# A change to a kernel

A Trainium2 kernel in raw Bass. Each change is traced through the code before it is run; then its result is given, and at the end why.

## The inputs

From the reference program:

~~~python
D_MODEL = 2048
BATCH = 1
SEQ = 256
DEPTH = 1
DEC_BATCH = 8
DEC_SEQ = 4
PAST_LEN = 2048
PAGE_SIZE = 128
MIX_WIDTH = D_MODEL
GLA_WIDTH = MIX_WIDTH // 2
GLA_HEADS = 4
GLA_DV = GLA_WIDTH // GLA_HEADS
GLA_DK = GLA_DV // 2
GLA_GATE_RANK = 16
GLA_TAU = 16.0
GLA_CHUNK = 16
MOBA_WIDTH = MIX_WIDTH - GLA_WIDTH
MOBA_HEADS = 8
MOBA_DH = MOBA_WIDTH // MOBA_HEADS
MOBA_BLOCK = 256
MOBA_TOPK = 3
MOBA_QBLOCK = 16
PEER_HEADS = 8
PEER_NKEYS = 128
PEER_EXPERTS = PEER_NKEYS * PEER_NKEYS
PEER_TOPK = 16
PEER_QDIM = 128
PEER_TOKEN_BLOCK = 128
PLE_DIM = 256
RMS_EPS = 1e-6
IN_WIDTHS = (GLA_HEADS * GLA_DK, GLA_HEADS * GLA_DK, GLA_WIDTH, GLA_WIDTH, GLA_GATE_RANK,
             MOBA_WIDTH, MOBA_WIDTH, MOBA_WIDTH)
IN_TOTAL = sum(IN_WIDTHS)
kernel_name = 'hymba_gla_moba_peer_decode_step'
_drawn_inputs = setup_inputs
def setup_inputs(seed: int = 0) -> dict:
    key = jax.random.key(seed)
    ks = jax.random.split(key, 24)
    n_pages = PAST_LEN // PAGE_SIZE
    n_used = DEC_BATCH * n_pages
    n_phys = n_used + (n_used + 3) // 4
    D = D_MODEL
    gla_k = GLA_HEADS * GLA_DK
    def nrm(k, shape, s=1.0):
        return s * jax.random.normal(k, shape, jnp.float32)
    return {
        'x_prompt': nrm(ks[0], (BATCH, SEQ, D)),
        'x_sample': nrm(ks[1], (DEC_BATCH, DEC_SEQ, D)),
        'cache_k': nrm(ks[2], (DEPTH, n_phys, PAGE_SIZE, MOBA_HEADS, MOBA_DH)),
        'cache_v': nrm(ks[3], (DEPTH, n_phys, PAGE_SIZE, MOBA_HEADS, MOBA_DH)),
        'state_gla': nrm(ks[4], (DEPTH, DEC_BATCH, GLA_HEADS, GLA_DK, GLA_DV)),
        'page_table': jax.random.permutation(ks[5], n_phys)[:n_used].reshape(DEC_BATCH, n_pages).astype(jnp.int32),
        'p_prompt': nrm(ks[6], (DEPTH, BATCH, SEQ, PLE_DIM)),
        'p_sample': nrm(ks[7], (DEPTH, DEC_BATCH, DEC_SEQ, PLE_DIM)),
        'g_mix': 1.0 + nrm(ks[8], (DEPTH, D), 0.1),
        'w_in': nrm(ks[9], (DEPTH, D, IN_TOTAL), D ** -0.5),
        'w_gate_up': nrm(ks[10], (DEPTH, GLA_GATE_RANK, gla_k), GLA_GATE_RANK ** -0.5),
        'b_gate': nrm(ks[11], (DEPTH, gla_k), 0.1),
        'g_gla_out': 1.0 + nrm(ks[12], (DEPTH, GLA_DV), 0.1),
        'w_out': nrm(ks[13], (DEPTH, MIX_WIDTH, D), MIX_WIDTH ** -0.5),
        'g_ffn': 1.0 + nrm(ks[14], (DEPTH, D), 0.1),
        'w_peer_q': nrm(ks[15], (DEPTH, D, PEER_HEADS * PEER_QDIM), D ** -0.5),
        'peer_sub_keys': nrm(ks[16], (DEPTH, PEER_HEADS, 2, PEER_NKEYS, PEER_QDIM // 2), (PEER_QDIM // 2) ** -0.5),
        'peer_u': nrm(ks[17], (DEPTH, PEER_EXPERTS, D), D ** -0.5),
        'peer_v': nrm(ks[18], (DEPTH, PEER_EXPERTS, D), PEER_HEADS ** -0.5),
        'w_ple_gate': nrm(ks[19], (DEPTH, D, D), D ** -0.5),
        'w_ple_proj': nrm(ks[20], (DEPTH, PLE_DIM, D), PLE_DIM ** -0.5),
        'g_final': 1.0 + nrm(ks[21], (D,), 0.1),
    }
def setup_inputs(seed=0):
    import zlib
    import numpy as np
    out = dict(_drawn_inputs(seed))
    spreads = {}
    factors = {}
    for name, (base, spread) in spreads.items():
        noise = np.random.default_rng([zlib.crc32(name.encode()), seed]).standard_normal(out[name].shape)
        drawn = base * np.exp(spread * noise) if base else spread * noise
        out[name] = __import__('jax').numpy.asarray(drawn.astype(out[name].dtype))
    for name, factor in factors.items():
        out[name] = (out[name] * factor).astype(out[name].dtype)
    return out
~~~

## The kernel

This version passes the check below. Parts that the changes do not touch are left out, as marked.

~~~python
from contextlib import ExitStack
import numpy as np
import concourse.bass as bass
from concourse import mybir
F32 = mybir.dt.float32
I32 = mybir.dt.int32
U32 = mybir.dt.uint32
ALU = mybir.AluOpType
ACT = mybir.ActivationFunctionType
AX = mybir.AxisListType
P = 128
D = 2048
KT = D // P
T = 256
DB, TQ = 8, 4
TS = DB * TQ
N = T + TS
PAST, PAGE = 2048, 128
NPG = PAST // PAGE
NBLK = PAST // 256
GH, GDK, GDV = 4, 128, 256
MH, DH = 8, 128
RANK = 16
PH, PK, PKEYS = 8, 16, 128
NEXP = PKEYS * PKEYS
HK = PH * PK
PLE = 256
EPS = 1e-6
NEG = -1e30
LOW = -3e38
SCALE = float(DH) ** -0.5
QG, KG, RG, VG, VM, QM, KM = 0, 4, 8, 16, 24, 32, 40
OT = VG
NIN = 48
NMO = 24
GT3 = (NIN - NMO) // DB
NOUT, NPQ, NPLE = 16, 8, 16
SLOTS = 4
WT = KT * P
WS = WT + KT * RANK
UNITS = 8
NU = 2 * P + TS
LAG = 20
UR, VR = 7, 5
EVEN = 2 * P - LAG
ROWS_AFTER = (0, 0, 0, 0, 0, 0, 0, 0, 3, 3, 3, 3, 3, 3, 3, 3)
GATE_ORDER = (3, 7, 11, 15, 14, 0, 1, 2, 4, 5, 6, 8, 9, 10, 12, 13)
TRANSIENT = 5
EMB_AT = (176, 184, 192, 200, 208, 244, 248, 252, 254)
LEVELS = (1, 2, 3, 4, 5, 6, 7)
NCONST = 12
class Link:
    def __init__(self, eng, sem):
        self.eng, self.sem, self.n, self.turn, self.per = eng, sem, 0, None, 0
    def count(self):
        return self.n if self.turn is None else self.turn * self.per + self.n
    def __call__(self, ins):
        self.n += 1
        ins.then_inc(self.sem, 1)
        self.eng.wait_ge(self.sem, self.count())
    def enter(self, turn, per):
        self.turn, self.per, self.first = turn, per, self.n
    def leave(self, turns):
        assert self.n - self.first == self.per, (self.n - self.first, self.per)
        self.n = self.first + turns * self.per
        self.turn = None
def program(nc, A, O):
    ctx = ExitStack()
    with ctx:
        def sb(name, shape, dt=F32):
            return ctx.enter_context(nc.sbuf_tensor(name, shape, dt))
        def sem(name):
            return ctx.enter_context(nc.semaphore(name))
        xT = sb("xT", [P, KT, N])
        aT = sb("aT", [P, KT, N])
        wring = sb("wring", [P, SLOTS, WS])
        big = sb("big", [P, 28160])
        ident = sb("ident", [P, P])
        ones = sb("ones", [P, P])
        masks = sb("masks", [P, len(LEVELS), P])
        subk = sb("subk", [P, PH, PKEYS])
        states = sb("states", [P, 3, GH * GDV])
        rstd = sb("rstd", [P, N])
        gmix = sb("gmix", [P, KT])
        gffn = sb("gffn", [P, KT])
        gfin = sb("gfin", [P, KT])
        ggla = sb("ggla", [P, 2])
        bgate = sb("bgate", [P, GH])
        pages = sb("pages", [1, DB * NPG], I32)
        small = sb("small", [P, 64])
        ebend = sb("ebend", [P, GH, DB])
        qe = sb("qe", [P, GH, TS])
        tokb = sb("tokb", [TS, DB])
        fold = sb("fold", [P, TS])
        proj = big[:, 0:NIN * N].rearrange("p (j n) -> p j n", n=N)
        vnat = big[:, NIN * N:NIN * N + 3 * D].rearrange("p (t c) -> p t c", c=D)
        kring = big[:, NIN * N + 3 * D:NIN * N + 3 * D + 8 * 1024].rearrange("p (g h k) -> p g h k", g=8, h=MH)
        vring = ([wring[:, SLOTS - 1, j * 1024:(j + 1) * 1024] for j in range(2)] + [states[:, j, :] for j in (1, 2)] +
                 [vnat[:, t, 0:1024] for t in range(3)] + [subk[:, :, :].rearrange("p h k -> p (h k)")])
        flatx = xT[:, :, :].rearrange("p k n -> p (k n)")
        flata = aT[:, :, :].rearrange("p k n -> p (k n)")
        chunk = [r[:, i * GH * N:(i + 1) * GH * N].rearrange("p (h n) -> p h n", n=N)
                 for r in (flatx, flata) for i in range(4)]
        cumb, dist_e, eq, ek, qs, ks = chunk[0:6]
        osq = flatx[:, 0:8 * N].rearrange("p (j n) -> p j n", n=N)
        st = states[:, :, :].rearrange("p s c -> p (s c)")
        gatt, gatt_s, gatt_top = st[:, 0:1024], st[0:TS, 1024:1152], st[:, 1152:1664]
        gtmp, gtmp_s = st[:, 1664:2688], st[0:TS, 2688:2816]
        gsp = st[:, 1024:2048]
        pdist = flata[:, 2304:2688]
        pbias = [flata[:, 2688 + i * 384:3072 + i * 384] for i in range(2)]
        pprob = [flata[:, 3456 + i * 384:3840 + i * 384] for i in range(2)]
        kflat = big[:, NIN * N + 3 * D:NIN * N + 3 * D + 8 * 1024]
        gstate = [kflat[:, i * 1024:(i + 1) * 1024] for i in range(2)]
        vb = [kflat[0:TS, (2 + i) * 1024:(3 + i) * 1024] for i in range(2)]
        kend = kflat[:, 4096:4096 + 3 * 512].rearrange("p (t c) -> p t c", c=512)
        kendT = kflat[:, 5632:5632 + GH * N].rearrange("p (h n) -> p h n", n=N)
        pprobT = [kflat[:, 6784 + i * 384:7168 + i * 384] for i in range(2)]
        late = flatx[:, GH * N:]
        sbias, sprob, sprobT, so = (late[:, a:b] for a, b in ((0, 512), (512, 1024), (1024, 1536), (1536, 2560)))
        sown = late[0:TS, 2560:2560 + DB * TS].rearrange("p (b k) -> p b k", k=TS)
        sownp, sownT = late[0:TS, 2816:2848], late[0:TS, 2848:2880]
        rows = late[:, 2880:3072]
        rowpair = [rows[:, i * TS:(i + 1) * TS] for i in range(2)]
        rowof = [rows[:, (2 + i) * TS:(3 + i) * TS] for i in range(4)]
        torows = late[0:TS, 3072:3072 + 3 * P]
# ... lines 127 to 187 left out
        passing = [late0, st[:, 0:D], late1]
        homes = [passing[p % 3] for p in range(8)] + [uring[(NU - UR + i) % UR] for i in range(UR)] + [cnat[:, 2, :]]
        again = [vring2[(NU - VR + i) % VR] for i in range(VR)]
        assert len(homes) == KT and len(again) == TRANSIENT
        home_of = {j: (again + homes[TRANSIENT:])[p] for p, j in enumerate(GATE_ORDER)}
# ... lines 193 to 207 left out
        ps = ctx.enter_context(nc.psum_tensor("ps", [P, 8, 512], F32))
        epsc = small[:, 20:21]
        def sems(text):
            return [sem(n) for n in text.split()]
# ... lines 212 to 241 left out
        u_in = [sem(f"u_in{k}") for k in range(UR)]
        vt_in = [sem(f"vt_in{k}") for k in range(VR)]
        top_done, exp_done, late_idx, u_read, gelu_done, coef_done = sems("top_done exp_done late_idx u_read gelu_done coef_done")
        diag_set, pe_units, yn_out, yt_mm, yt_out = sems("diag_set pe_units yn_out yt_mm yt_out")
# ... lines 246 to 255 left out
        HS_OUT, HST_MM, HST_OUT, GATES_MM, GATES_OUT, HS_NEW, HS_SQ, SS_MM, SS_OUT, YS_READY = range(1, 11)
        block = ctx.enter_context(nc.Block())
        TT = [(0, P), (P, P), (T, TS)]
        NG = NPG // 4
        W_OUT, W_PQ = NMO // SLOTS, (NMO + NOUT) // SLOTS
        n_pages = A["kT"].shape[0]
        tile_of = lambda j: min(j // P, 2)
        turns = NU // UNITS
        heads = 2 * PH
        tops = [0, 1]
        for i in range(1, heads):
            tops += [i + 1] * (i + 1 < heads) + [heads + i - 1] * (i <= PH)
        exps = []
        for i in range(heads):
            exps += [i] + [heads + i - 2] * (2 <= i <= PH + 1)
        def then_plain(eng):
            eng.sem_inc(waits_over, 1)
        @block.sync
        def _(sp):
# ... lines 275 to 281 left out
            def weights(turn, width, src, first):
                for k in range(SLOTS):
                    sp.wait_ge(w_slots_free, (turn + first) * SLOTS + k + 1)
                    sp.dma_start(wring[:, k, 0:width], src[bass.ds(turn * SLOTS + k, 1), :, :]
                                 .rearrange("a p w -> p (a w)")).then_inc(w_in[k], 16)
            def k_pages(b, *groups):
                for g in groups:
                    sp.wait_ge(k_free, b * NG + g + 1)
                    for pg in range(4):
                        page = sp.value_load(pages[0:1, bass.ds(b * NPG + g * 4 + pg, 1)], min_val=0, max_val=n_pages - 1)
                        sp.dma_start(kring[:, (g % 2) * 4 + pg, :, :].rearrange("p h k -> p (h k)"),
                                     A["kT"][bass.ds(page, 1), :, :].rearrange("a p c -> p (a c)")).then_inc(k_in[g % 2], 16)
            def v_pages(b, *pairs):
                for g in pairs:
                    sp.wait_ge(v_free, b * 2 * NG + g + 1)
                    for pg in range(2):
                        page = sp.value_load(pages[0:1, bass.ds(b * NPG + g * 2 + pg, 1)], min_val=0, max_val=n_pages - 1)
                        sp.dma_start(vring[(g % 4) * 2 + pg],
                                     A["v"][bass.ds(page, 1), :, :].rearrange("a p c -> p (a c)")).then_inc(v_in[g % 4], 16)
            def gla_weights(b, j):
                sp.wait_ge(gproj_free, b * GT3 + j + 1)
                sp.dma_start(wring[:, j, 0:WT], A["w_in"][bass.ds(b * GT3 + j, 1), :, :]
                             .rearrange("a p w -> p (a w)")).then_inc(gproj_in[j], 16)
# ... lines 305 to 366 left out
                    sp.wait_ge(gs_out, 1)
                    sp.dma_start(O["s_prompt"], gsp).then_inc(kv_stored, 16)
            sp.dma_start(pleT, A["pleT"]).then_inc(ple_in, 16)
            sp.wait_ge(top_done, tops.index(heads + PH - 1) + 1)
            for k in range(2):
                sp.dma_start(pnat[k], A["w_pp"][:, k, :]).then_inc(ple_in, 16)
            sp.dma_start(gfins, A["g_fins"]).then_inc(ple_in, 16)
            sp.dma_start(alike2, A["alike"]).then_inc(ple_in, 16)
            for p in range(NPLE):
                if p == 0:
                    sp.wait_ge(emb_mm, len(EMB_AT))
                if p == 2:
                    sp.wait_ge(yt_mm, 2)
                if 3 <= p < 8:
                    sp.wait_ge(tile_mm, p - 2)
                if 8 <= p < 8 + UR:
                    sp.wait_ge(u_read, NU - UR + (p - 8) + 1)
                if p == 8 + UR:
                    sp.wait_ge(u_read, NU)
                sp.dma_start(homes[p], A["w_ple"][GATE_ORDER[p], :, :]).then_inc(wple_in[p][0], 16)
            for p in range(TRANSIENT):
                sp.wait_ge(pe_units, NU - VR + p + 1)
                sp.dma_start(again[p], A["w_ple"][GATE_ORDER[p], :, :]).then_inc(again_in[p], 16)
            for q in range(4):
                sp.wait_ge(y_ready, 4 * q + 4)
                sp.dma_start(O["y"][:, :, 512 * q:512 * q + 512], embt[:, :, 512 * q:512 * q + 512]).then_inc(stored, 16)
            sp.wait_ge(sample_step, YS_READY)
            sp.dma_start(O["y_s"], hs).then_inc(stored, 16)
            sp.wait_ge(stored, 80)
        @block.gpsimd
        def _(pool):
            pool.memset(ones[:, :], 1.0).then_inc(ones_set, 1)
            def state_load(b, par):
                pool.dma_start(gstate[par], A["s0"][bass.ds(b, 1), :, :].rearrange("a p c -> p (a c)")).then_inc(state_in[par], 16)
            def state_store(b, par):
                pool.wait_ge(state_new, b + 1)
                then_plain(pool)
                pool.dma_start(O["s_new"][bass.ds(b, 1), :, :].rearrange("a p c -> p (a c)"), gstate[par]).then_inc(state_out, 16)
                pool.wait_ge(state_out, (b + 1) * 16)
                then_plain(pool)
            pool.wait_ge(sot_mm, DB)
            state_load(0, 0)
            state_load(1, 1)
            with pool.Fori(0, DB // 2 - 1) as i:
                for par in range(2):
                    state_store(2 * i + par, par)
                    state_load(2 * i + 2 + par, par)
            for par in range(2):
                state_store(DB - 2 + par, par)
            pool.memset(small[:, 21:22], 0.0).then_inc(states_gone, 1)
            def gather_u(j):
                if j < 2 * P and j % PK == 0:
                    pool.wait_ge(top_done, tops.index(j // PK) + 1)
                if j == 2 * P:
                    pool.wait_ge(late_idx, 1)
                if j >= UR:
                    pool.wait_ge(u_read, j - UR + 1)
                then_plain(pool)
                pool.indirect_dma_start(uring[j % UR], None, A["u"],
                                        bass.IndirectOffsetOnAxis(ap=eidx[:, j:j + 1], axis=0)).then_inc(u_in[j % UR], 16)
            def gather_v(j):
                before = j - VR
                if before >= 0:
                    pool.wait_ge(pe_units, before + 1)
                then_plain(pool)
                pool.indirect_dma_start(vring2[j % VR], None, A["vt"],
                                        bass.IndirectOffsetOnAxis(ap=eidx[:, j:j + 1], axis=0)).then_inc(vt_in[j % VR], 16)
            for j in range(LAG):
                gather_u(j)
            for j in range(EVEN):
                if j == 1:
                    pool.wait_ge(query_mm, NPQ)
                if j == 3:
                    pool.wait_ge(cn_mm, 12)
                gather_u(j + LAG)
                gather_v(j)
            for j in range(EVEN, 2 * P):
                gather_v(j)
                if (j - EVEN) % 2:
                    gather_u(2 * P + (j - EVEN) // 2)
            for j in range(2 * P + LAG // 2, NU):
                gather_u(j)
            for j in range(2 * P, NU):
                gather_v(j)
        @block.scalar
        def _(act):
            own = Link(act, act_own)
            for q in range(4):
                act.dma_start(xT[:, 4 * q:4 * q + 4, :], A["xT"][:, 4 * q:4 * q + 4, :]).then_inc(x_in[q], 16)
            def root(n):
                act.wait_ge(sum_sq, n)
                act.activation(rstd[:, :], ps[:, 7, 0:N], ACT.Sqrt, bias=epsc, scale=1.0 / D).then_inc(roots, 1)
            def copy_out(i, first, dst):
                for k in range(SLOTS):
                    act.wait_ge(w_slots_free, (i + first) * SLOTS + k + 1 + SLOTS)
                    act.activation(dst[:, bass.ds(i * SLOTS + k, 1), :].rearrange("p a n -> p (a n)"), ps[:, k, 0:N],
                                   ACT.Copy).then_inc(banks_free, 1)
            def values_out(q0):
                for t, (lo, n) in enumerate(TT):
                    for q in range(2):
                        m = 6 * (q0 == 0) + 2 * t + q
                        act.wait_ge(vt_done, m + 1)
                        act.activation(vnat[0:n, t, (q0 + q) * 512:(q0 + q + 1) * 512], ps[0:n, m % 4, :], ACT.Copy).then_inc(vt_out, 1)
            act.wait_ge(eps_set, 1)
            for q in range(4):
                act.wait_ge(x_in[q], 16)
                act.activation(sq1[:, 4 * q:4 * q + 4, :], xT[:, 4 * q:4 * q + 4, :], ACT.Square).then_inc(squares, 1)
            root(1)
            act.wait_ge(z_done, 1)
            act.activation(zT, ps[0:RANK, 6, 0:N], ACT.Copy).then_inc(z_out, 1)
            act.wait_ge(const_in, 16 * NCONST)
            act.wait_ge(gate_mm, 1)
            for h in range(GH):
                act.activation(eq[:, h, :], ps[:, 4 + h, 0:N],
                               ACT.Identity, bias=bgate[:, h:h + 1]).then_inc(gate_out, 1)
            act.wait_ge(gate_out, GH)
            own(act.activation(ek, eq, ACT.Abs))
            own(act.activation(ek, ek, ACT.Exp, scale=-1.0))
            act.activation(ek, ek, ACT.Ln, bias=1.0).then_inc(loga_ln, 1)
            with act.Fori(0, NMO // SLOTS) as i:
                copy_out(i, 0, proj[:, NIN - NMO:NIN, :])
            values_out(2)
            def gla_out(b, j):
                act.wait_ge(gproj_free, b * GT3 + j + 1 + GT3)
                act.activation(proj[:, bass.ds(b * GT3 + j, 1), :].rearrange("p a n -> p (a n)"), ps[:, 3, 0:N], ACT.Copy).then_inc(gbank_free, 1)
            with act.Fori(0, DB) as b:
                gla_out(b, 0)
                act.wait_ge(sc_out, b + 1)
                act.activation(sprob, sprob, ACT.Exp, bias=small[:, 16:17], accum_out=small[:, 17:18]).then_inc(sx_done, 1)
                act.activation(sownp, sownp, ACT.Exp, bias=small[0:TS, 16:17], accum_out=small[0:TS, 19:20]).then_inc(sx_done, 1)
                gla_out(b, 1)
                act.wait_ge(pT_mm, b + 1)
                act.activation(sprobT, ps[:, 4, :], ACT.Copy).then_inc(pT_out, 1)
                act.activation(sownT, ps[0:TS, 5, 0:TS], ACT.Copy).then_inc(pT_out, 1)
                gla_out(b, 2)
                act.wait_ge(pv_done, b + 1)
                act.wait_ge(rden_done, b + 1)
                act.activation(so[:, 0:512], ps[:, 6, :], ACT.Copy, scale=small[:, 18:19]).then_inc(so_out, 1)
                act.activation(so[:, 512:1024], ps[:, 7, :], ACT.Copy, scale=small[:, 18:19]).then_inc(so_out, 1)
            values_out(0)
            act.activation(proj[:, RG:RG + 8, :], proj[:, RG:RG + 8, :], ACT.Silu).then_inc(silu_done, 1)
            act.wait_ge(kend_in, 1)
            act.activation(kendT, kendT, ACT.Exp).then_inc(kexp_out, 1)
            act.activation(qe[:, :, :], cumb[:, :, T:N], ACT.Exp).then_inc(kexp_out, 1)
            act.activation(ebend[:, :, :], cumb[:, :, T + TQ - 1:N:TQ], ACT.Exp).then_inc(kexp_out, 1)
            def decays(m):
                n = N if m < 2 else T
                act.wait_ge(exps_in, m + 1)
                act.activation(eq[:, :, 0:n], dist_e[:, :, 0:n], ACT.Relu, scale=-1.0)
                own(act.activation(ek[:, :, 0:n], dist_e[:, :, 0:n], ACT.Relu))
                act.activation(eq[:, :, 0:n], eq[:, :, 0:n], ACT.Exp, scale=-1.0)
                act.activation(ek[:, :, 0:n], ek[:, :, 0:n], ACT.Exp, scale=-1.0).then_inc(exps_out, 1)
            def prompt_exps(h):
                s = h % 2
                if h >= 2:
                    act.wait_ge(pq_s, h - 1)
                act.activation(pbias[s], pdist, ACT.Copy, scale=2.0 ** (-8.0 * (h + 1) / MH)).then_inc(pb_done, 1)
                act.wait_ge(pq_s, h + 1)
                for q, (lo, n) in enumerate(((0, P), (P, 2 * P))):
                    act.activation(pprob[s][:, lo:lo + n], pprob[s][:, lo:lo + n], ACT.Exp, bias=small[:, 4 * s + q:4 * s + q + 1],
                                   accum_out=small[:, 8 + 4 * s + q:9 + 4 * s + q]).then_inc(pe_done, 1)
            def prompt_copies(h):
                act.wait_ge(pt_mm, h + 1)
                act.activation(pprobT[h % 2], ps[:, 7, 0:384], ACT.Copy).then_inc(pt_out, 1)
                act.wait_ge(po_mm, h + 1)
                act.activation(proj[:, OT + 8 + h, 0:T], ps[:, 7, 0:T], ACT.Copy).then_inc(po_out, 1)
# ... lines 533 to 553 left out
            def query_copied(h):
                act.wait_ge(query_mm, h + 1)
                act.activation(qpT[:, h, :], ps[:, h % 2, 0:N], ACT.Copy).then_inc(query_out, 1)
            def scores_copied(h):
                act.wait_ge(score_mm, h + 1)
                for hf in range(2):
                    act.activation(scores01[:, h, :, hf, :], ps[:, 2 + 2 * (h % 2) + hf, 0:2 * P].rearrange("p (t k) -> p t k", k=P),
                                   ACT.Copy).then_inc(score_out, 1)
            def turned(t):
                for q in range(4):
                    act.wait_ge(cn_mm, 4 * t + q + 1)
                    act.activation(cnat[:, t, q * 512:(q + 1) * 512], ps[:, 4 + q, :], ACT.Copy).then_inc(cn_out, 1)
            def exponentials(head):
                c = slice(head * PK, (head + 1) * PK)
                act.wait_ge(top_done, tops.index(head) + 1)
                act.activation(weight[:, c], topv[:, c], ACT.Exp, bias=negm[:, head:head + 1],
                               accum_out=rsum[:, head:head + 1]).then_inc(exp_done, 1)
            def gelu(turn_):
                c = slice(turn_ * UNITS, (turn_ + 1) * UNITS)
                act.wait_ge(u_read, (turn_ + 1) * UNITS)
                act.activation(ghid[:, c], hid[:, c], ACT.Gelu).then_inc(gelu_done, 1)
            query_copied(0)
            scores_copied(0)
            turned(0)
            for h in range(1, NPQ):
                query_copied(h)
                if h >= 2:
                    scores_copied(h - 1)
                if h == 3:
                    exponentials(0)
                if h == 6:
                    gelu(0)
            scores_copied(NPQ - 1)
            turned(1)
            act.wait_ge(states_gone, 1)
            act.wait_ge(kv_stored, 16 * 5)
            for q in range(4):
                act.wait_ge(score_mm, PH + q + 1)
                act.activation(scores2[:, q // 2, 4 * (q % 2):4 * (q % 2) + 4].rearrange("p a k -> p (a k)"), ps[:, q, :], ACT.Copy).then_inc(score_out, 1)
            turned(2)
            def embedding_out(m):
                act.wait_ge(emb_mm, m + 1)
                if m < 4:
                    act.activation(cnat[:, 0, m * 512:(m + 1) * 512], ps[:, 1 + m % 3, :], ACT.Copy).then_inc(emb_out, 1)
                elif m == 4:
                    act.activation(embs, ps[:, 1 + m % 3, :], ACT.Copy).then_inc(emb_out, 1)
                else:
                    act.wait_ge(u_read, 2 * P)
                    act.activation(cnat[:, 1, (m - 5) * 512:(m - 4) * 512], ps[:, 1 + m % 3, :], ACT.Copy).then_inc(emb_out, 1)
            def diagonals(a, b):
                for j in range(a, b):
                    act.wait_ge(coef_done, j // UNITS + 1)
                    if j >= 4:
                        act.wait_ge(pe_units, j - 3)
                    token, n = (ident, P) if j < 2 * P else (fold, TS)
                    act.activation(diag[:, j % 4, 0:n], token[:, :], ACT.Copy, scale=coef[:, j:j + 1]).then_inc(diag_set, 1)
                    if j - 2 in EMB_AT[:-1]:
                        embedding_out(EMB_AT.index(j - 2))
            def natural_out(t):
                act.wait_ge(pe_units, (t + 1) * P)
                for c in range(4):
                    act.activation(ynat[t][:, c * 512:(c + 1) * 512], ps[:, 4 * t + c, :], ACT.Copy).then_inc(yn_out, 1)
            def square(j):
                act.wait_ge(el_done, j + 1)
                if j >= 2:
                    act.wait_ge(sq_summed, j - 1)
                act.activation(pairs(sqr[j % 2]), emb[:, GATE_ORDER[j], :, :], ACT.Square).then_inc(sqr_done, 1)
            for turn_ in range(2 * heads):
                if turn_ >= 2:
                    diagonals((turn_ - 2) * UNITS, (turn_ - 1) * UNITS)
                    if turn_ - 2 == P // UNITS:
                        natural_out(0)
                if turn_ % 2 == 0 and turn_ > 0:
                    exponentials(turn_ // 2)
                if turn_ % 2 and 2 <= turn_ // 2 <= PH + 1:
                    exponentials(heads + turn_ // 2 - 2)
                if turn_:
                    gelu(turn_)
            diagonals(2 * P - 2 * UNITS, 2 * P)
            embedding_out(len(EMB_AT) - 1)
            natural_out(1)
            gelu(2 * heads)
            done = 2 * P
            for j in range(NPLE):
                diagonals(done, done + ROWS_AFTER[j])
                done += ROWS_AFTER[j]
                act.wait_ge(tile_mm, j + 1)
                if j >= 2:
                    act.wait_ge(gate_done, j - 1)
                act.activation(gate[j % 2], ps[:, 4 + j % 4, 0:T], ACT.Sigmoid).then_inc(sig_done, 1)
                if j:
                    square(j - 1)
                if j in (0, 3, 6):
                    gelu(2 * heads + 1 + j // 3)
            square(NPLE - 1)
            act.wait_ge(ssq_mm, 1)
            act.activation(rstd[:, 0:T], ps[:, 3, 0:T], ACT.Sqrt, bias=epsc, scale=1.0 / D).then_inc(roots, 1)
            diagonals(done, NU)
            act.wait_ge(pe_units, NU)
            act.wait_ge(u_read, NU)
            act.activation(hs, ps[:, 0, :], ACT.Copy).then_inc(sample_step, 1)
            act.wait_ge(sample_step, HST_MM)
            act.activation(hsT, ps[:, 1, :], ACT.Copy).then_inc(sample_step, 1)
            act.wait_ge(sample_step, GATES_MM)
            act.activation(gates, ps[:, 2, :], ACT.Sigmoid).then_inc(sample_step, 1)
            act.wait_ge(sample_step, HS_NEW)
            act.activation(junk, hs, ACT.Square, accum_out=ssum).then_inc(sample_step, 1)
            act.wait_ge(sample_step, SS_MM)
            act.activation(ssum, ps[:, 1, 0:1], ACT.Sqrt, bias=epsc, scale=1.0 / D).then_inc(sample_step, 1)
        @block.tensor
        def _(pe):
            for s_, n in ((w_slots_free, SLOTS), (banks_free, SLOTS), (k_free, 2), (v_free, 4), (sot_out, 1),
                          (gproj_free, GT3), (gbank_free, 1)):
                pe.sem_inc(s_, n)
            def sum_squares(n):
                pe.wait_ge(sq_added, n)
                pe.matmul(ps[:, 7, 0:N], ones[:, :], rstd[:, :], start=True, stop=True).then_inc(sum_sq, 1)
            def tiles(i, first, rhs, normed_first=None):
                for k in range(SLOTS):
                    pe.wait_ge(w_in[k], (i + first + 1) * 16)
                    pe.wait_ge(banks_free, (i + first) * SLOTS + k + 1)
                    for kt in range(KT):
                        if k == 0 and normed_first is not None:
                            pe.wait_ge(normed, normed_first + kt + 1)
                        mm = pe.matmul(ps[:, k, 0:N], wring[:, k, kt * P:(kt + 1) * P], rhs[:, kt, :],
                                       start=(kt == 0), stop=(kt == KT - 1))
                    mm.then_inc(w_slots_free, 1)
            pe.wait_ge(ones_set, 1)
            sum_squares(1)
            pe.wait_ge(const_in, 16 * NCONST)
            for kt in range(KT):
                pe.wait_ge(normed, kt + 1)
                mm = pe.matmul(ps[0:RANK, 6, 0:N], wz[:, kt, :], aT[:, kt, :], start=(kt == 0), stop=(kt == KT - 1))
            mm.then_inc(z_done, 1)
            pe.wait_ge(z_out, 1)
            for h in range(GH):
                mm = pe.matmul(ps[:, 4 + h, 0:N], wgu[:, h * P:(h + 1) * P], zT, start=True, stop=True)
            mm.then_inc(gate_mm, 1)
            with pe.Fori(0, NMO // SLOTS) as i:
                tiles(i, 0, aT)
            def turn_values(q0):
                for t, (lo, n) in enumerate(TT):
                    for q in range(2):
                        m = 6 * (q0 == 0) + 2 * t + q
                        if m >= 4:
                            pe.wait_ge(vt_out, m - 3)
                        for f in range(4):
                            mm = pe.transpose(ps[0:n, m % 4, f * P:(f + 1) * P], proj[:, VG + 4 * (q0 + q) + f, lo:lo + n], ident[:, :])
                        mm.then_inc(vt_done, 1)
            pe.wait_ge(banks_free, SLOTS + NMO)
            turn_values(2)
            pe.wait_ge(vt_out, 6)
            def pages_scores(b, g):
                if g == 0:
                    pe.wait_ge(qp_done, b + 1)
                pe.wait_ge(k_in[g % 2], (b * 2 + g // 2 + 1) * 64)
                for h in range(MH):
                    for j in range(4):
                        mm = pe.matmul(ps[j * TS:(j + 1) * TS, 0, g * PAGE:(g + 1) * PAGE], qpad[:, h * TS:(h + 1) * TS],
                                       kring[:, (g % 2) * 4 + j, h, :], start=(h == 0), stop=(h == MH - 1), tile_position=(0, j * TS))
                mm.then_inc(k_free, 1)
                if g == NG - 1:
                    for h in range(MH):
                        mm = pe.matmul(ps[0:TS, 1, 0:TS], qpad[:, h * TS:(h + 1) * TS], proj[:, KM + h, T:N], start=(h == 0), stop=(h == MH - 1))
                    mm.then_inc(qk_done, 1)
            def block_sums(b):
                pe.wait_ge(psum_in, b + 1)
                for a in range(2):
                    mm = pe.matmul(ps[0:TS, 2, a:NBLK:2], rowpair[a], psum8[:, 0:NG], start=True, stop=True)
                mm.then_inc(bsum_mm, 1)
            def masks_back(b):
                pe.wait_ge(sel_in, b + 1)
                for a in range(2):
                    mm = pe.matmul(ps[:, 2, 0:NG], torows[:, a * P:(a + 1) * P], s8[:, 40 + a:48:2], start=(a == 0), stop=(a == 1))
                mm.then_inc(sel_mm, 1)
            def row_maxima(b):
                pe.wait_ge(max_in, b + 1)
                for j in range(4):
                    mm = pe.matmul(ps[0:TS, 2, j:j + 1], rowof[j], psum8[:, 4:5], start=True, stop=True)
                mm.then_inc(max_mm, 1)
            def maximum_back(b):
                pe.wait_ge(top_in, b + 1)
                pe.matmul(ps[:, 2, 0:1], torows[:, 2 * P:3 * P], s8[:, 48:49], start=True, stop=True).then_inc(top_mm, 1)
            def turn(b):
                pe.wait_ge(sx_done, 2 * b + 2)
                then_plain(pe)
                for g in range(NG):
                    pe.transpose(ps[:, 4, g * P:(g + 1) * P], sprob[:, g * PAGE:(g + 1) * PAGE], ident[:, :])
                pe.transpose(ps[0:TS, 5, 0:TS], sownp, ident[0:TS, 0:TS]).then_inc(pT_mm, 1)
                pe.matmul(ps[:, 2, 0:1], alike, small[:, 17:18], start=True, stop=False)
                pe.matmul(ps[:, 2, 0:1], torows[:, 2 * P:3 * P], small[0:TS, 19:20], start=False, stop=True).then_inc(den_mm, 1)
            def gla_tile(b, j, second):
                if not second:
                    pe.wait_ge(gproj_in[j], (b + 1) * 16)
                    pe.wait_ge(gbank_free, b * GT3 + j + 1)
                for kt in range(KT // 2 * second, KT // 2 * (1 + second)):
                    mm = pe.matmul(ps[:, 3, 0:N], wring[:, j, kt * P:(kt + 1) * P], aT[:, kt, :],
                                   start=(kt == 0), stop=(kt == KT - 1))
                if second:
                    mm.then_inc(gproj_free, 1)
# ... lines 754 to 771 left out
            def own_heads(b):
                pe.wait_ge(so_out, 2 * b + 2)
                pe.wait_ge(sot_out, b + 1)
                for h in range(MH):
                    mm = pe.matmul(ps[:, 1, TS + h * TQ:TS + (h + 1) * TQ], so[:, h * DH:(h + 1) * DH], fold[:, h * TQ:(h + 1) * TQ], start=True, stop=True)
                mm.then_inc(sot_mm, 1)
            def request(b, heads=True, following=2):
                gla_tile(b, 0, 0)
                if following > 0:
# ... lines 781 to 789 left out
                maximum_back(b)
                if heads:
                    own_heads(b - 1)
                gla_tile(b, 1, 1)
                turn(b)
                gla_tile(b, 2, 0)
                def early(b):
                    if following > 1:
                        pages_scores(b + 2, 0)
                    if following > 0:
                        block_sums(b + 1)
# ... lines 801 to 804 left out
            block_sums(0)
            request(0, heads=False)
            with pe.Fori(1, DB - 2) as b:
                request(b)
# ... lines 809 to 841 left out
            def prompt_scores(h):
                if h:
                    pe.wait_ge(pq_s, h)
                pe.matmul(ps[:, 6, 0:P], proj[:, QM + h, 0:P], proj[:, KM + h, 0:P], start=True, stop=True)
                pe.matmul(ps[:, 6, P:3 * P], proj[:, QM + h, P:T], proj[:, KM + h, 0:T], start=True, stop=True).then_inc(pq_mm, 1)
# ... lines 847 to 894 left out
            def out_half(k, half):
                for kt in range(8 * half, 8 * half + 8):
                    if not half:
                        pe.wait_ge(og_done, kt + 1)
                    mm = pe.matmul(ps[:, k, 0:N], wring[:, k, kt * P:(kt + 1) * P], proj[:, OT + kt, :], start=(kt == 8), stop=(kt == 7))
                if not half:
                    mm.then_inc(w_slots_free, 1)
# ... lines 902 to 995 left out
            def back(t):
                pe.wait_ge(yn_out, 4 * t + 4)
                for kt in range(KT):
                    mm = pe.transpose(ps[:, 4 * t + kt // 4, (kt % 4) * P:(kt % 4 + 1) * P], ynat[t][:, kt * P:(kt + 1) * P], ident[:, :])
                mm.then_inc(yt_mm, 1)
            def prompt_rows(a, b):
                for j in range(a, b):
                    t = j // P
                    pe.wait_ge(diag_set, j + 1)
                    pe.wait_ge(vt_in[j % VR], (j // VR + 1) * 16)
                    for c in range(4):
                        mm = pe.matmul(ps[:, 4 * t + c, :], diag[:, j % 4, :], vring2[j % VR][:, c * 512:(c + 1) * 512],
                                       start=(j % P == 0), stop=(j % P == P - 1), skip_group_check=True)
                    mm.then_inc(pe_units, 1)
            def sample_residual():
                pe.wait_ge(yt_out, 1)
                for f in range(4):
                    for c in range(4):
                        pe.matmul(ps[c * TS:(c + 1) * TS, 0, f * P:(f + 1) * P], xT[:, 4 * c + f, T:N], ident[:, :],
                                  start=(f == 0), stop=False, tile_position=(0, c * TS), skip_group_check=True)
            def sample_rows(a, b):
                for j in range(a, b):
                    pe.wait_ge(diag_set, j + 1)
                    pe.wait_ge(vt_in[j % VR], (j // VR + 1) * 16)
                    for c in range(4):
                        mm = pe.matmul(ps[c * TS:(c + 1) * TS, 0, :], diag[:, j % 4, 0:TS], vring2[j % VR][:, c * 512:(c + 1) * 512],
                                       start=False, stop=(j == NU - 1), tile_position=(0, c * TS), skip_group_check=True)
                    mm.then_inc(pe_units, 1)
            def gate_tile(j):
                pe.wait_ge(*wple_in[j])
                if j >= 4:
                    pe.wait_ge(sig_done, j - 3)
                for kt in range(KT):
                    mm = pe.matmul(ps[:, 4 + j % 4, 0:T], homes[j][:, kt * P:(kt + 1) * P], xT[:, kt, 0:T], start=(kt == 0), stop=(kt == KT - 1))
                mm.then_inc(tile_mm, 1)
# ... lines 1031 to 1041 left out
            done = 2 * P
            for j in range(NPLE):
                gate_tile(j)
                sample_rows(done, done + ROWS_AFTER[j])
                done += ROWS_AFTER[j]
            pe.wait_ge(sq_summed, NPLE)
            pe.matmul(ps[:, 3, 0:T], ones[:, :], sqa, start=True, stop=True).then_inc(ssq_mm, 1)
            sample_rows(done, NU)
            pe.wait_ge(sample_step, HS_OUT)
            for f in range(4):
# ... lines 1052 to 1067 left out
        def _(dve):
            own = Link(dve, dve_own)
            dve.memset(epsc, EPS).then_inc(eps_set, 1)
            def normalise(n, src, dst, gain, then):
                dve.wait_ge(roots, n)
                own(dve.reciprocal(rstd[:, :], rstd[:, :]))
                for kt in range(KT):
                    dve.scalar_tensor_tensor(out=dst[:, kt, :], in0=src[:, kt, :], scalar=gain[:, kt:kt + 1],
                                             in1=rstd[:, :], op0=ALU.mult, op1=ALU.mult).then_inc(then, 1)
            def add_square(x_):
                own(dve.tensor_tensor(sqt, x_, x_, ALU.mult))
                own(dve.tensor_tensor(rstd[:, :], rstd[:, :], sqt, ALU.add))
# ... lines 1080 to 1109 left out
            def queries(b):
                dve.tensor_copy(qpad.rearrange("p (h x) -> p h x", x=TS + TQ)[:, :, 0:TQ],
                                proj[:, QM:QM + MH, bass.ds(T + b * TQ, TQ)]).then_inc(qp_done, 1)
# ... lines 1113 to 1145 left out
            def heads_out(b):
                dve.wait_ge(sot_mm, b + 1)
                dve.tensor_copy(proj[:, OT + 8:OT + 16, bass.ds(T + b * TQ, TQ)],
                                ps[:, 1, TS:2 * TS].rearrange("p (h t) -> p h t", t=TQ)).then_inc(sot_out, 1)
# ... lines 1150 to 1168 left out
            def distances(m):
                B = 2 << m
                n = N if m < 2 else T
                blocks = lambda a: a.rearrange("p (c x) -> p c x", x=B)
                for h in range(GH):
                    src = blocks(cumb[:, h, 0:n])
                    ins = dve.tensor_tensor(blocks(dist_e[:, h, 0:n]), src, src[:, :, B // 2 - 1:B // 2].broadcast_to([P, n // B, B]), ALU.subtract)
                ins.then_inc(exps_in, 1)
            def decayed(m):
                n = N if m < 2 else T
                dve.wait_ge(exps_out, m + 1)
                dve.tensor_tensor(qs[:, :, 0:n], proj[:, QG:QG + 4, 0:n], eq[:, :, 0:n], ALU.mult)
                dve.tensor_tensor(ks[:, :, 0:n], proj[:, KG:KG + 4, 0:n], ek[:, :, 0:n], ALU.mult).then_inc(lev_in, 1)
                dve.wait_ge(lev_in, m + 2)
# ... lines 1183 to 1201 left out
            def own_values(b):
                dve.tensor_scalar(vb[b % 2], vnat[0:TS, 2, 0:1024], tokb[:, b:b + 1], None, ALU.mult).then_inc(vb_done, 1)
            def request_state(b):
                dve.wait_ge(state_mm, b + 1)
                dve.tensor_copy(proj[:, OT:OT + 8, T + b * TQ:T + (b + 1) * TQ], ps[:, 3, 0:8 * TQ].rearrange("p (j t) -> p j t", t=TQ))
                for h in range(GH):
                    s_ = gstate[b % 2][:, h * GDV:(h + 1) * GDV]
                    ins = dve.scalar_tensor_tensor(out=s_, in0=s_, scalar=ebend[:, h, b:b + 1],
                                                   in1=ps[:, 4 + h // 2, (h % 2) * GDV:(h % 2 + 1) * GDV], op0=ALU.mult, op1=ALU.add)
                ins.then_inc(state_new, 1)
# ... lines 1212 to 1220 left out
            def prompt_probabilities(h):
                s = h % 2
                dve.wait_ge(pe_done, 2 * h + 2)
                own(dve.reciprocal(small[:, 8 + 4 * s:10 + 4 * s], small[:, 8 + 4 * s:10 + 4 * s]))
                dve.tensor_scalar(pprob[s][:, 0:P], pprob[s][:, 0:P], small[:, 8 + 4 * s:9 + 4 * s], None, ALU.mult)
                dve.tensor_scalar(pprob[s][:, P:3 * P], pprob[s][:, P:3 * P], small[:, 9 + 4 * s:10 + 4 * s], None, ALU.mult).then_inc(pp_done, 1)
# ... lines 1227 to 1294 left out
            def top_lists(head):
                scores = scores01[:, head % PH, head // PH] if head < heads else scores2[:, :, head - heads]
                own(dve.tensor_copy(two, scores))
                then_plain(dve)
                top16([two[:, s] for s in range(2)], [half[:, s] for s in range(2)], [halfi[:, s] for s in range(2)])
                own(dve.tensor_copy(halff, halfi))
# ... lines 1301 to 1322 left out
            def weights_of(head):
                c = slice(head * PK, (head + 1) * PK)
                dve.wait_ge(exp_done, exps.index(head) + 1)
                own(dve.reciprocal(rsum[:, head:head + 1], rsum[:, head:head + 1]))
                own(dve.tensor_scalar(weight[:, c], weight[:, c], rsum[:, head:head + 1], None, ALU.mult))
            def coefficients(turn_):
                c = slice(turn_ * UNITS, (turn_ + 1) * UNITS)
                dve.wait_ge(gelu_done, turn_ + 1)
                dve.tensor_tensor(coef[:, c], weight[:, c], ghid[:, c], ALU.mult).then_inc(coef_done, 1)
            def dots(a, b):
                for j in range(a, b):
                    dve.wait_ge(u_in[j % UR], (j // UR + 1) * 16)
                    if j:
                        dve.wait_ge(u_read, j)
                    dve.tensor_tensor_reduce(prod, uring[j % UR], cnat[:, tile_of(j), :], 1.0, 0.0, ALU.mult, ALU.add,
                                             hid[:, j:j + 1]).then_inc(u_read, 1)
            def quarters(x):
                for g in range(1, 4):
                    part = slice(TS * g, TS * g + TS)
                    ins = dve.tensor_copy(x[part, 2 * P:2 * P + TS], x[part, 2 * P + TS * g:2 * P + TS * g + TS])
                return ins
            def add_back(t):
                lo, n = TT[t]
                dve.wait_ge(yt_mm, t + 1)
                for q in range(4):
                    x_ = xT[:, 4 * q:4 * q + 4, lo:lo + n]
                    ins = dve.tensor_tensor(x_, x_, ps[:, 4 * (t % 2) + q, :].rearrange("p (k n) -> p k n", n=P)[:, :, 0:n], ALU.add)
                ins.then_inc(yt_out, 1)
            dve.wait_ge(score_out, 2)
            top_lists(0)
            top_pairs(0)
            dve.wait_ge(cn_out, 4)
            for i in range(heads):
                j0 = i * PK
                more, rest = i + 1 < heads, 1 <= i <= PH
                if i + 1 < PH:
                    dve.wait_ge(score_out, 2 * i + 4)
                dots(j0, j0 + 2)
                if more:
                    top_lists(i + 1)
                dots(j0 + 2, j0 + 6)
                if more:
                    top_pairs(i + 1)
                if i:
                    coefficients(2 * i - 1)
                weights_of(i)
                dots(j0 + 6, j0 + 10)
                if rest:
                    dve.wait_ge(score_out, 2 * PH + 4)
                    top_lists(heads + i - 1)
                coefficients(2 * i)
                dots(j0 + 10, j0 + 14)
                if rest:
                    top_pairs(heads + i - 1)
                if 2 <= i <= PH + 1:
                    weights_of(heads + i - 2)
                if i == PH + 1:
                    dve.wait_ge(top_done, len(tops) - (heads - 2 - i))
                    quarters(eidx).then_inc(late_idx, 1)
                    own(quarters(weight))
                    add_back(0)
                dots(j0 + 14, j0 + 16)
            def gated(j):
                e_ = emb[:, GATE_ORDER[j], :, :]
                if j == 0:
                    dve.wait_ge(emb_out, len(EMB_AT))
                dve.wait_ge(sig_done, j + 1)
                dve.tensor_tensor(e_, e_, pairs(gate[j % 2]), ALU.mult).then_inc(gate_done, 1)
                dve.wait_ge(gate_done, j + 1)
                dve.tensor_tensor(e_, e_, pairs(xT[:, GATE_ORDER[j], 0:T]), ALU.add).then_inc(el_done, 1)
                if j:
                    square_added(j - 1)
            def square_added(j):
                dve.wait_ge(sqr_done, j + 1)
                if j == 0:
                    dve.tensor_copy(sqa, sqr[0]).then_inc(sq_summed, 1)
                else:
                    dve.wait_ge(sq_summed, j)
                    dve.tensor_tensor(sqa, sqa, sqr[j % 2], ALU.add).then_inc(sq_summed, 1)
            coefficients(2 * heads - 1)
            dots(2 * P, 2 * P + 8)
            add_back(1)
            coefficients(2 * heads)
            dots(2 * P + 8, 2 * P + 16)
            gated(0)
            coefficients(2 * heads + 1)
            dots(2 * P + 16, 2 * P + 19)
            gated(1)
            dots(2 * P + 19, 2 * P + 22)
            gated(2)
            dots(2 * P + 22, 2 * P + 24)
            gated(3)
            coefficients(2 * heads + 2)
            dots(2 * P + 24, 2 * P + 27)
            gated(4)
            dots(2 * P + 27, 2 * P + 30)
            gated(5)
            dots(2 * P + 30, NU)
            gated(6)
            coefficients(2 * heads + 3)
            for j in range(7, NPLE):
                gated(j)
            square_added(NPLE - 1)
            dve.wait_ge(roots, 3)
            own(dve.reciprocal(rstd[:, 0:T], rstd[:, 0:T]))
            for j in range(NPLE):
                dve.scalar_tensor_tensor(out=emb[:, j, :, :], in0=emb[:, j, :, :], scalar=gfin[:, j:j + 1], in1=pairs(rstd[:, 0:T]),
                                         op0=ALU.mult, op1=ALU.mult).then_inc(y_ready, 1)
            dve.wait_ge(sample_step, HST_MM)
            dve.wait_ge(sample_step, GATES_OUT)
            own(dve.tensor_tensor(gates, gates, embs, ALU.mult))
            dve.tensor_tensor(hs, hs, gates, ALU.add).then_inc(sample_step, 1)
            dve.wait_ge(sample_step, SS_OUT)
            own(dve.reciprocal(ssum, ssum))
            dve.scalar_tensor_tensor(out=hs, in0=hs, scalar=ssum, in1=gfins, op0=ALU.mult, op1=ALU.mult).then_inc(sample_step, 1)
def _weight_tiles(w):
    r, c = w.shape
    return w.reshape(r // P, P, c // P, P).transpose(2, 1, 0, 3).reshape(c // P, P, -1)
def _features(x):
    return x.T.reshape(-1, P, x.shape[0]).transpose(1, 0, 2)
def _constants():
    s, t = np.arange(P)[:, None], np.arange(P)[None, :]
    masks = [((s >> m) == (t >> m)) & ((s >> (m - 1)) % 2 == 0) & ((t >> (m - 1)) % 2 == 1) for m in LEVELS]
    q, k = np.arange(P)[:, None], np.arange(T)[None, :]
    dist = [np.where(q + P * i >= k, k - q - P * i, NEG) for i in range(2)]
    slope = 2.0 ** (-8.0 * np.arange(1, MH + 1) / MH)
    row_slope, row_q = np.repeat(slope, TQ)[:, None], np.tile(np.arange(TQ), MH)[:, None]
    past = (row_slope * (np.arange(PAST)[None, :] - PAST - row_q)).reshape(TS, NPG // 4, 4, PAGE).transpose(2, 0, 1, 3).reshape(P, -1)
    row = np.arange(P)[:, None]
    of_query = row % TS == np.arange(TS)
    pair = [of_query & (row // 64 == a) for a in range(2)]
    page = [of_query & (row // TS == j) for j in range(4)]
    tok = np.arange(TS)
    own = [np.where((tok // TQ == b) & (tok % TQ <= row_q), row_slope * (tok % TQ - row_q), NEG) for b in range(DB)]
    f = lambda a: np.ascontiguousarray(a, dtype=np.float32)
    return {
        "ident": f(np.eye(P)),
        "masks": f(np.stack(masks, 1)),
        "pdist": f(np.concatenate([dist[0][:, 0:P], dist[1]], 1)),
        "sbias": f(past),
        "sown": f(np.stack(own, 1)),
        "rows": f(np.concatenate(pair + page, 1)),
        "torows": f(np.concatenate([pair[0].T, pair[1].T, of_query.T], 1)),
        "alike": f(row % TS == row.T % TS),
        "tokb": f(tok[:, None] // TQ == np.arange(DB)),
        "fold": f(np.arange(P)[:, None] % TS == tok),
    }
def kernel(**inputs):
    import concourse.bacc as bacc
    from concourse.bass_utils import run_bass_kernel_spmd
    x = {k: np.asarray(v) for k, v in inputs.items()}
    w_in = x["w_in"][0]
    c = np.cumsum([0, 512, 512, 1024, 1024, RANK, 1024, 1024, 1024])
    col = lambda i: w_in[:, c[i]:c[i + 1]]
    gain = lambda g: g.reshape(-1, P).T
    tokens = np.concatenate([x["x_prompt"].reshape(T, D), x["x_sample"].reshape(TS, D)])
    ple = np.concatenate([x["p_prompt"].reshape(T, PLE), x["p_sample"].reshape(TS, PLE)])
    arrays = {
        "xT": _features(tokens),
        "pleT": _features(ple),
        "w_in": _weight_tiles(np.concatenate([col(0), col(1), col(3), col(2), col(7), col(5), col(6)], 1)),
        "w_z": col(4).reshape(KT, P, RANK).transpose(1, 0, 2),
        "w_gu": x["w_gate_up"][0],
        "b_gate": gain(x["b_gate"][0]),
        "g_mix": gain(x["g_mix"][0]),
        "g_ffn": gain(x["g_ffn"][0]),
        "g_fin": gain(x["g_final"]),
        "g_gla": gain(x["g_gla_out"][0]),
        "w_out": _weight_tiles(x["w_out"][0]),
        "w_pq": _weight_tiles(x["w_peer_q"][0]),
        "w_ple": _weight_tiles(x["w_ple_gate"][0]),
        "w_plen": x["w_ple_gate"][0].reshape(KT, P, D),
        "g_fins": np.repeat(x["g_final"].reshape(4, 1, 512), TS, axis=1).reshape(P, 512),
        "w_pp": x["w_ple_proj"][0].reshape(PLE // P, P, D).transpose(1, 0, 2),
        "subk": x["peer_sub_keys"][0].transpose(1, 3, 0, 2).reshape(P, PH, PKEYS),
        "u": x["peer_u"][0],
        "vt": x["peer_v"][0],
        "kT": x["cache_k"][0].transpose(0, 3, 2, 1).reshape(-1, DH, MH * PAGE),
        "v": x["cache_v"][0].reshape(-1, PAGE, MH * DH),
        "pages": x["page_table"].reshape(1, DB * NPG),
        "s0": x["state_gla"][0].transpose(0, 2, 1, 3).reshape(DB, GDK, GH * GDV),
# ... lines 1504 to 1508 left out
    A = {k[3:]: nc.dram_tensor(k, v.shape, mybir.dt.from_np(v.dtype), kind="ExternalInput").ap() for k, v in arrays.items()}
    O = {k: nc.dram_tensor("out_" + k, list(v), F32, kind="ExternalOutput").ap() for k, v in outs.items()}
# ... lines 1511 to 1521 left out
~~~

## The check

Each version is built for the chip and then run in the instruction-level simulator with its race detector on. The run must end, and the outputs must be finite and agree with the reference within bounds. A version can fail by a data race, a semaphore race, a deadlock, NaN or inf, wrong values, a read of memory that it has not written, or a refusal by the build. The simulator fills memory that was never written with NaN and refuses most reads of bytes that still belong to an earlier tile.

## Change 1, to the kernel above

~~~diff
--- before.py
+++ after.py
@@ -43,7 +43,7 @@
 LAG = 20
 UR, VR = 7, 5
 EVEN = 2 * P - LAG
-ROWS_AFTER = (0, 0, 0, 0, 0, 0, 0, 0, 3, 3, 3, 3, 3, 3, 3, 3)
+ROWS_AFTER = (0, 0, 0, 1, 1, 1, 1, 1, 0, 0, 3, 4, 4, 4, 4, 4)
 GATE_ORDER = (3, 7, 11, 15, 14, 0, 1, 2, 4, 5, 6, 8, 9, 10, 12, 13)
 TRANSIENT = 5
 EMB_AT = (176, 184, 192, 200, 208, 244, 248, 252, 254)
@@ -444,9 +444,12 @@
                 gather_v(j)
                 if (j - EVEN) % 2:
                     gather_u(2 * P + (j - EVEN) // 2)
-            for j in range(2 * P + LAG // 2, NU):
+            for j in range(VR):
+                gather_u(2 * P + LAG // 2 + j)
+                gather_v(2 * P + j)
+            for j in range(2 * P + LAG // 2 + VR, NU):
                 gather_u(j)
-            for j in range(2 * P, NU):
+            for j in range(2 * P + VR, NU):
                 gather_v(j)
         @block.scalar
         def _(act):
@@ -643,7 +646,7 @@
                 act.activation(gate[j % 2], ps[:, 4 + j % 4, 0:T], ACT.Sigmoid).then_inc(sig_done, 1)
                 if j:
                     square(j - 1)
-                if j in (0, 3, 6):
+                if j in (0, 3, 8):
                     gelu(2 * heads + 1 + j // 3)
             square(NPLE - 1)
             act.wait_ge(ssq_mm, 1)
@@ -1419,8 +1422,9 @@
             gated(5)
             dots(2 * P + 30, NU)
             gated(6)
+            gated(7)
             coefficients(2 * heads + 3)
-            for j in range(7, NPLE):
+            for j in range(8, NPLE):
                 gated(j)
             square_added(NPLE - 1)
             dve.wait_ge(roots, 3)
~~~

### Trace

1. The hunks, in order.
 - `ROWS_AFTER` moves late-unit rows among the 16 gate steps. It drives `diagonals` on the scalar engine (`diag` slots, `diag_set`) and `sample_rows` on the tensor engine (PSUM bank 0, `vring2`, `pe_units`).
 - The gpsimd loop interleaves `gather_u(266+j)` with `gather_v(256+j)` for j = 0..4, then runs u 271..287 and v 261..287. It touches `uring`, `vring2`, `u_in`, `vt_in`.
 - The third late `gelu` moves from j = 6 to j = 8.
 - On the vector engine `gated(7)` moves before `coefficients(2 * heads + 3)`, and the following loop starts at 8.

2. Row totals. NU = 256 + 32 = 288. The new tuple sums to 5 + 3 + 20 = 28, so `done` ends at 284 and `sample_rows(done, NU)` and `diagonals(done, NU)` cover 284..287. Both engines use the same tuple. Rows 256..260 follow tiles 3..7; 261..263 follow tile 10; 264..267, 268..271, 272..275, 276..279, 280..283 follow tiles 11..15. Every unit occurs once.

3. Gather coverage. The EVEN loop issues u 256..265 from `2 * P + (j - EVEN) // 2` and v through 255. The new loop takes u 266..270 and v 256..260; the two tails start at 266 + 5 = 271 and 256 + 5 = 261. Nothing is skipped or repeated. The order within each ring is still ascending, so `vt_in[j % VR]` at `(j // VR + 1) * 16` keeps its meaning: for 256 that is slot 1, value 832.

4. Is a v slot overwritten early? `gather_v(256)` waits for `pe_units` 252, hence row 251, the previous user of slot 1. `gather_v(260)` waits for 256, row 255. The previous increments of that `vt_in` were awaited by the tensor engine before the row, so two in-flight DMAs never share a count. The index read of `eidx[:, 256]` follows `gather_u(256)` on the same queue, which waited for `late_idx`. Closed.

5. Does an earlier v gather hit another user of those bytes? Formerly v 256 came after `u_read` 281, thus after `add_back(1)`. Now it may land before `back(1)` reads `ynat[1]`. The layouts of `ynat` and `vring2` are in lines left out. What is printed: `natural_out(0)` fills `ynat[0]` while `vring2` is in full use, and the SP queue's `if p == 2: sp.wait_ge(yt_mm, 2)` protects `homes[2] = late1`, which points to `ynat[1]` being in `late1`. No printed line places it in `vring2`. The suspicion stays small but is not fully closed.

6. Can the v waits starve u? u 271 now stands behind v 260, which needs `pe_units` 256. Row 255 needs v 255 (issued), diagonal 255 and `coefficients(31)`. That needs `gelu(31)` with `u_read` 256, all from u gathers of 255 and below. `gather_u(270)` waits for `u_read` 264, and `dots(2 * P, 2 * P + 8)` supplies it from gathers already issued. `add_back(1)` lies after those dots and needs `yt_mm` 2, which hangs on rows through 255 and `natural_out(1)`. No cycle.

7. Early steps. Scalar j = 0: sigmoid 0, then `gelu(33)` waits for `u_read` 272; dots 264..271 come before `gated(0)` on the vector engine. `gated(0)` finds `sig_done` 1, then `coefficients(33)` gets `gelu_done` 34. j = 3: diagonal 256 needs `coef_done` 33, given by `coefficients(32)` before `gated(0)`, and `pe_units` 253. Sigmoid 3 needs `gate_done` 2; `square(2)` needs `el_done` 3, from `gated(2)` after dots through 277; `gelu(34)` needs `u_read` 280, and those dots precede `gated(3)`. Closed.

8. Rows 256..260. `j - 2 in EMB_AT[:-1]` has maximum 252, so diagonal 256 triggers no copy. Slot 0 was used by row 252, covered by `pe_units` 253. Diagonal 260 at j = 7 waits for 257, and row 256 runs after tile 3. The tensor engine at row 260 needs `diag_set` 261, issued at the start of scalar step 7, before the wait for tile 7. No mutual wait.

9. Bank 0. Row 256 now runs after tile 3 instead of tile 8. `sample_residual` waits for `yt_out` 1, after `add_back(0)` has read banks 0..3. Its call is in left-out lines, but the printed gate loop holds only `gate_tile` and `sample_rows`, so it is not among the gate steps. The rows use `start=False` on the accumulation already opened. Gates use banks 4..7, embedding copies banks 1..3. The final reader waits for `pe_units` NU. No new reader of bank 0 meets the rows.

10. The moved `gelu`. At j = 8 the index is 33 + 8 // 3 = 35, the same turn as 33 + 6 // 3. Before it on that engine stands `square(7)`, needing `el_done` 8. With `gated(7)` left after `coefficients(35)` this would be a cycle: the coefficients need `gelu_done` 36. The fourth hunk puts `gated(7)` first. It needs `sig_done` 8 (scalar j = 7) and, through `square_added(6)`, `sqr_done` 7, also j = 7. Closed.

11. Scalar j = 8 further. `tile_mm` 9 needs `homes[8]`, whose load waits for `u_read` 282; the vector engine reaches 288 before `gated(6)`. u 287 needs only `u_read` 281, and dots 280..282 sit before `gated(4)`. `gate_done` 7 is given by `gated(6)`. At j = 9 `gate_done` 8 is from `gated(7)`, and `square(8)` needs `gated(8)`, which needs `coefficients(35)`, which needs `gelu(35)` already issued at j = 8. Order holds.

12. Later rows. j = 10: diagonals 261..263 need at most `pe_units` 260, reached after tile 7. v 261 follows u 287, which has its `u_read` 281. j = 11: diagonals 264..267 need `coef_done` 34 and `pe_units` 264, i.e. row 263 after tile 10. Four rows per step fit four `diag` slots exactly: 267 waits for 264, none for a row of its own step. j = 13: coefficients 34 exist. j = 15: 280..283 need `coef_done` 36, done before `gated(8)`, and `pe_units` 280, rows through 279 after tile 14.

13. The end. The tensor engine waits for `sq_summed` 16 before rows 284..287; the scalar engine's `square(15)` precedes its `ssq_mm` wait and needs only tile 15 and the vector engine. Diagonal 287 needs `pe_units` 284, row 283 after tile 15. v 287 waits for 283. SP's `again` loads wait for 284..288 after all `homes` loads. On the vector engine `range(8, NPLE)` with the explicit `gated(7)` leaves 16 `gated` calls and ordered `sq_summed` counts. Sums and their order are unchanged, so values stay.

14. Weighing. No new operand, shape or space arises. The most dangerous change is `gelu(35)` behind `square(7)`, closed by the added `gated(7)`. The riskiest access is the early `gather_v(256..260)`, ordered by `pool.wait_ge(pe_units, before + 1)`, with only the unprinted aliasing left open. The forecast is a pass.

Verdict before the run: it passes the check (chance of passing: 90 in 100).

### Result

The version passed the check. It also gave the right result on a Trainium2 chip.

## Why change 1 passed

A near version deadlocked:

~~~text
DeadlockException: Deadlock detected!
simulate(): machine quiescent with 9 timeline(s) still parked — deadlock:
  The program has branches, so an instruction said to be still to come may never run.
  Core 0: ACT is stuck at I-6253 (Activation, kernel.py:577): u_read (Sem222) is 288 and must be >= 296. Everything found on this core that adds to it has run; DVE I-15200 (ISA, kernel.py:1340) is the last in program order.
  Core 0: SP is stuck at I-1906 (DMACopy, kernel.py:389): pe_units (Sem226) is 261 and must be >= 284. PE I-10584 (Matmult, kernel.py:1024) would add 1, but comes 4 instructions after I-10580, where PE is stuck; 26 more instructions would add to it.
[cut]
~~~

From that version to this one:

~~~diff
--- before.py
+++ after.py
@@ -648,5 +648,5 @@
                     square(j - 1)
                 if j in (0, 3, 8):
-                    gelu(2 * heads + 1 + (j + 1) // 3)
+                    gelu(2 * heads + 1 + j // 3)
             square(NPLE - 1)
             act.wait_ge(ssq_mm, 1)
~~~

The place most easily broken is the third late `gelu`, moved to `if j in (0, 3, 8):`. Its turn comes from `gelu(2 * heads + 1 + j // 3)`: j = 0, 3, 8 give 33, 34, 35. Both 6 // 3 and 8 // 3 are 2, so the turn stays 35 and waits for `u_read` (35 + 1) * 8 = 288, exactly NU.

The near version has `(j + 1) // 3`. That still gives 33 and 34, but at j = 8 it gives 36 and a wait for 296. The message says so: ACT is stuck with `u_read` 288 "and must be >= 296", with every adder run. With ACT stopped there, the diagonals of j = 10 are never issued. `pe_units` stays at 261 (rows through 260), and PE is likely parked on `diag_set` for row 261. SP waits for 284, the first `again` load. The 1 + 26 missing increments are rows 261..287.

The move needs one more thing: `square(7)` now precedes `gelu(35)` and waits for `el_done` 8. `gated(7)` supplies it because it stands before `coefficients(2 * heads + 3)`, which needs `gelu_done` 36. The order without it was not run.

The rule comes from the code and the message: a wait may not ask for more increments than the program makes, nor for one that stands behind itself.

The trace in hindsight. The forecast was right. Steps 10 and 11 decided it: step 10 recomputed turn 35 at j = 8 and saw why `gated(7)` must precede the coefficients; step 11 put `u_read` 288 before `gated(6)`.

Step 12 is false in one place: "need at most `pe_units` 260, reached after tile 7". Row 259 follows tile 6, so 260 is reached after tile 6; row 260 after tile 7 makes it 261. The conclusion stands.

Step 5 rested on left-out layouts of `ynat` and `vring2`, and step 9 on the unprinted place of the `sample_residual` call. The clean run settles both for the simulator. The correct result on the chip agrees, though one right result does not exclude a race.

To carry over. When a call guarded by a loop index moves to another iteration, recompute every argument derived from that index and compare the resulting wait with the total increments the program makes. Then check that waits now standing before the call do not depend on what it signals.
